# A change to a kernel

A Trainium2 kernel in raw Bass. Each change is traced through the code before it is run; then its result is given, and at the end why.

## The inputs

From the reference program:

~~~python
D_MODEL = 2048
BATCH = 1
SEQ = 512
DEPTH = 1
DEC_BATCH = 8
DEC_SEQ = 16
PAST_LEN = 256
CHUNK = 64
GLA_HEADS = 4
GLA_DK = D_MODEL // 2
GLA_DV = D_MODEL
GLA_DK_HEAD = GLA_DK // GLA_HEADS
GLA_DV_HEAD = GLA_DV // GLA_HEADS
GLA_GATE_RANK = 16
GLA_GATE_NORM = 16.0
CONV_CH = D_MODEL // 2
CONV_WIDTH = 31
PEER_HEADS = 8
PEER_NKEYS = 128
PEER_EXPERTS = PEER_NKEYS * PEER_NKEYS
PEER_DQ = 256
PEER_DQ_HALF = PEER_DQ // 2
PEER_TOPK = 16
PEER_BLOCK = 128
EPS = 1e-6
IN_WIDTHS = (GLA_DK, GLA_DK, GLA_DV, GLA_DV, GLA_GATE_RANK, 2 * CONV_CH, D_MODEL, D_MODEL)
D_IN = GLA_DK * 2 + GLA_DV * 2 + GLA_GATE_RANK + 2 * CONV_CH + 2 * D_MODEL
kernel_name = 'hybrid_gla_conformer_peer_stream_step'
_drawn_inputs = setup_inputs
def setup_inputs(seed: int = 0) -> dict:
    key = jax.random.key(seed)
    ks = jax.random.split(key, 32)
    D = D_MODEL
    L = DEPTH
    def nrm(k, shape, s):
        return jax.random.normal(k, shape, jnp.float32) * s
    return {
        'x_prompt': nrm(ks[0], (BATCH, SEQ, D), 1.0),
        'x_sample': nrm(ks[1], (DEC_BATCH, DEC_SEQ, D), 1.0),
        'state_gla': nrm(ks[2], (L, DEC_BATCH, GLA_HEADS, GLA_DK_HEAD, GLA_DV_HEAD), 0.1),
        'cache_conv': nrm(ks[3], (L, DEC_BATCH, CONV_WIDTH - 1, CONV_CH), 0.5),
        'c_prompt': nrm(ks[4], (BATCH, D), 1.0),
        'c_sample': nrm(ks[5], (DEC_BATCH, D), 1.0),
        'w_ada': nrm(ks[6], (L, D, 6 * D), 0.5 * D ** -0.5),
        'b_ada': nrm(ks[7], (L, 6 * D), 0.02),
        'g_pre_mix': 1.0 + nrm(ks[8], (L, D), 0.02),
        'g_post_mix': 1.0 + nrm(ks[9], (L, D), 0.02),
        'w_in': nrm(ks[10], (L, D, D_IN), D ** -0.5),
        'w_alpha_up': nrm(ks[11], (L, GLA_GATE_RANK, GLA_DK), GLA_GATE_RANK ** -0.5),
        'b_alpha': nrm(ks[12], (L, GLA_DK), 0.1),
        'g_gla_out': 1.0 + nrm(ks[13], (L, GLA_DV_HEAD), 0.02),
        'w_gla_o': nrm(ks[14], (L, GLA_DV, D), GLA_DV ** -0.5),
        'w_dw': nrm(ks[15], (L, CONV_WIDTH, CONV_CH), CONV_WIDTH ** -0.5),
        'b_dw': nrm(ks[16], (L, CONV_CH), 0.02),
        'g_conv_ln': 1.0 + nrm(ks[17], (L, CONV_CH), 0.02),
        'b_conv_ln': nrm(ks[18], (L, CONV_CH), 0.02),
        'w_conv_o': nrm(ks[19], (L, CONV_CH, D), CONV_CH ** -0.5),
        'w_out': nrm(ks[20], (L, D, D), D ** -0.5),
        'g_pre_ffn': 1.0 + nrm(ks[21], (L, D), 0.02),
        'g_post_ffn': 1.0 + nrm(ks[22], (L, D), 0.02),
        'w_pq': nrm(ks[23], (L, D, PEER_HEADS * PEER_DQ), D ** -0.5),
        'k_sub1': nrm(ks[24], (L, PEER_NKEYS, PEER_DQ_HALF), PEER_DQ_HALF ** -0.5),
        'k_sub2': nrm(ks[25], (L, PEER_NKEYS, PEER_DQ_HALF), PEER_DQ_HALF ** -0.5),
        'u_exp': nrm(ks[26], (L, PEER_EXPERTS, D), D ** -0.5),
        'v_exp': nrm(ks[27], (L, PEER_EXPERTS, D), 0.25),
    }
def setup_inputs(seed=0):
    import zlib
    import numpy as np
    out = dict(_drawn_inputs(seed))
    spreads = {}
    factors = {'g_gla_out': 2.719, 'b_conv_ln': 2.904, 'g_post_ffn': 8.0}
    for name, (base, spread) in spreads.items():
        noise = np.random.default_rng([zlib.crc32(name.encode()), seed]).standard_normal(out[name].shape)
        drawn = base * np.exp(spread * noise) if base else spread * noise
        out[name] = __import__('jax').numpy.asarray(drawn.astype(out[name].dtype))
    for name, factor in factors.items():
        out[name] = (out[name] * factor).astype(out[name].dtype)
    return out
~~~

## The kernel

This version passes the check below. Parts that the changes do not touch are left out, as marked.

~~~python
from contextlib import ExitStack, contextmanager
import numpy as np
import concourse.bass as bass
from concourse import mybir
F32 = mybir.dt.float32
F32R = mybir.dt.float32r
U32 = mybir.dt.uint32
ALU = mybir.AluOpType
ACT = mybir.ActivationFunctionType
AX = mybir.AxisListType
P = 128
D = 2048
NP_TOK = 512
STREAMS = 8
ST_TOK = 16
NTOK = NP_TOK + STREAMS * ST_TOK
TT = NTOK // P
TP = NP_TOK // P
KD = D // P
NSEQ = 1 + STREAMS
# ... lines 21 to 24 left out
DK = HEADS * DKH
DV = HEADS * DVH
RANK = 16
# ... lines 28 to 35 left out
EPS = 1e-6
GATE_NORM = 16.0
NCOL = 512
QK = 4
QPC = KD // QK
C_Q, C_K, C_V, C_R = 0, DK, 2 * DK, 2 * DK + DV
# ... lines 42 to 46 left out
K_ID, K_CUMP, K_RESTP, K_CUMS, K_RESTS, K_ONES, K_IOTA = (P * n for n in range(7))
# ... lines 48 to 50 left out
K_END = K_TOK + TT
ND = 3
DN = ND * P
GT = tuple(range(ND, TT))
UNIT = 1024
# ... lines 56 to 75 left out
        self.eng, self.sem, self.base, self.n = eng, sem, 0, 0
# ... lines 77 to 83 left out
        self.outer, self.before = (self.base, self.n), self.base + self.n
# ... lines 85 to 93 left out
def _build(nc, a, stack):
    stage_sems = []
    def sem(name):
        stage_sems.append(nc.alloc_semaphore(name))
        return stage_sems[-1]
    @contextmanager
    def stage():
        before = len(stage_sems)
# ... lines 102 to 108 left out
    def sb(st, name, shape, dt=F32):
        return st.enter_context(nc.sbuf_tensor(name, shape, dt))
# ... lines 111 to 115 left out
    d_o = dram("d_o", (NTOK, DV))
    d_mb, d_m, d_mix = (dram(n, (NTOK, D)) for n in ("d_mb", "d_m", "d_mix"))
# ... lines 118 to 122 left out
    kc = sb(stack, "kc", [P, K_END])
    area = -(-nc.sbuf_base // 32) * 32
    sb(stack, "act_area", [P, 2 * TT * KD * P])
    half = 4 * TT * KD * P
    act_hi = nc.alloc_sbuf_tensor_at("act_hi", [P, TT, KD, P], F32R, offset=area)
    act_lo = nc.alloc_sbuf_tensor_at("act_lo", [P, TT, KD, P], F32R, offset=area + half)
# ... lines 129 to 132 left out
    ps = stack.enter_context(nc.psum_tensor("ps", [P, 8, NCOL], F32))
    ident = kc[:, K_ID:K_ID + P]
# ... lines 135 to 138 left out
    acc_done = sem("acc_done")
    bank_free = sem("bank_free")
    s_const = sem("s_const")
    l_act, l_dve, l_pool = sem("l_act"), sem("l_dve"), sem("l_pool")
    t_ready = sem("t_ready")
    t_taken = sem("t_taken")
# ... lines 145 to 152 left out
    def load_quarter(sp, c, q, src):
        sp.wait_ge(w_split, c * QPC + (q + 1))
        sp.dma_start(w_in_st[:, q], src).then_inc(w_landed[q], 16)
    def split_hi(act, c, q, sums):
        act.wait_ge(w_landed[q], c * 16 + 16)
        if q == 1:
            act.wait_ge(acc_done, sums)
        else:
            act.wait_ge(w_used, c * (QPC - 1) + max(q, 1))
        act.activation(w_hi[:, q % 2], w_in_st[:, q], ACT.Copy).then_inc(w_hi_done, 1)
    def split_lo(dve, c, q):
        dve.wait_ge(w_hi_done, c * QPC + (q + 1))
        dve.tensor_tensor(w_lo[:, q % 2], w_in_st[:, q], w_hi[:, q % 2].bitcast(F32),
                          ALU.subtract).then_inc(w_split, 1)
    def product(pe, out, lhs, rhs, first, last):
        pe.matmul(out, lhs[0], rhs[0], start=first, stop=False)
        pe.matmul(out, lhs[0], rhs[1], start=False, stop=False)
        return pe.matmul(out, lhs[1], rhs[0], start=False, stop=last)
    def multiply_chunk(pe, c, g, quarters=QPC, q0=0, between=None):
        for q in range(quarters):
            pe.wait_ge(w_split, c * QPC + (q0 + q + 1 + QPC))
            for t in range(TT):
                if q == 0:
                    pe.wait_ge(bank_free, g * TT + (t + 1))
                for kk in range(QK):
                    k = q * QK + kk
                    at = (slice(None), t, k)
                    mm = product(pe, ps[:, t], (act_hi[at], act_lo[at]),
                                 (w_hi[:, (q0 + q) % 2, kk], w_lo[:, (q0 + q) % 2, kk]),
                                 k == 0, k == quarters * QK - 1)
                if q == quarters - 1:
                    mm.then_inc(acc_done, 1)
            if q < quarters - 1:
                mm.then_inc(w_used, 1)
            if between:
                between(q)
# ... lines 189 to 215 stand in the diff
        def _(act):
# ... lines 217 to 225 stand in the diff
            lk.mark(dve.memset(c_hi[:].bitcast(F32), 0.0))
            lk.mark(dve.memset(c_lo[:].bitcast(F32), 0.0))
            dve.wait_ge(s_csig, 1)
            lk.mark(dve.tensor_tensor(c_in[:], c_in[:], c_sig[:], ALU.mult))
            lk.sync()
            lk.mark(dve.tensor_copy(c_hi[:, :, 0:NSEQ], c_in[:]))
            lk.sync()
# ... lines 233 to 270 stand in the diff
    t_count = [0]
    def transpose_group(pe, G, g, src):
        pe.wait_ge(t_taken, G + 1)
        for j in range(4):
            mm = pe.transpose(ps[:, 4 + g, j * P:(j + 1) * P], src[:, j * P:(j + 1) * P], ident)
        mm.then_inc(t_ready, 1)
    def take_hi(act, G, g, t):
        act.wait_ge(t_ready, G + 1)
        act.activation(act_hi[:, bass.ds(t, 1), 4 * g:4 * g + 4].rearrange("p o j n -> p (o j n)"),
                       ps[:, 4 + g], ACT.Copy).then_inc(t_hi, 1)
    def take_lo(dve, G, g, t):
        dve.wait_ge(t_hi, G + 1)
        dve.tensor_tensor(act_lo[:, bass.ds(t, 1), 4 * g:4 * g + 4].rearrange("p o j n -> p (o j n)"),
                          ps[:, 4 + g],
                          act_hi[:, bass.ds(t, 1), 4 * g:4 * g + 4].rearrange("p o j n -> p (o j n)").bitcast(F32),
                          ALU.subtract).then_inc(t_taken, 1)
    def norm_stage(name, src, col_shift, col_scale, g_row, G0, credit, residual=None):
        with stage() as (st, block):
# ... lines 289 to 292 left out
            g9 = ht[0:NSEQ]
# ... lines 294 to 386 left out
            if residual is not None:
                @block.gpsimd
                def _(pool):
                    pool.sem_inc(xr_free, 1)
                    with pool.Fori(0, TT) as t:
                        pool.wait_ge(s_x2, t * 4 + 4)
                        pool.sem_inc(store_gate, 1)
                        pool.dma_start(d_x2[bass.ds(t * P, P), :], xt[:]).then_inc(s_kept, 16)
                        pool.wait_ge(h_ready, t * 4 + 6)
                        pool.sem_inc(store_gate, 1)
                        pool.dma_start(d_h2[bass.ds(t * P, P), :], ht[:]).then_inc(s_kept, 16)
# ... lines 398 to 400 left out
            def _(pe):
                pe.wait_ge(s_gain, 1 if residual is None else 2)
                with pe.Fori(0, TT) as t:
# ... lines 404 to 410 left out
                    for g in range(4):
                        cols = slice(g * NCOL, (g + 1) * NCOL)
                        pe.wait_ge(h_ready, t * 4 + (g + 1))
                        pe.matmul(ps[:, g % 2], rowsel[:], gain[:, cols], start=True, stop=True).then_inc(e_ready, 1)
                        pe.matmul(ps[:, 2 + g % 2], rowsel[:], shift[:, cols], start=True, stop=True).then_inc(e_ready, 1)
# ... lines 416 to 423 stand in the diff
    c_u0 = c_v0 + DV // NCOL
    c_r0 = c_u0 + 2 * (CC // NCOL)
    c_g0 = c_r0 + DV // NCOL
    c_end2 = c_g0 + 2 * D // NCOL
    ln_scope = main_scope.enter_context(ExitStack())
# ... lines 429 to 432 left out
    at = np.cumsum([0, NTOK, HIST + NP_TOK, STREAMS * (HIST + ST_TOK), NP_TOK, NTOK - NP_TOK, TAPS + 1]).tolist()
# ... lines 434 to 439 left out
    with stage() as (st, block):
# ... lines 441 to 443 left out
        w_alpha = sb(st, "w_alpha_sb", [RANK + 1, NCOL])
# ... lines 445 to 450 left out
        s_wal = sem("s_wal")
# ... lines 452 to 460 left out
        outs_v = 2 * NHALF
        outs_u = outs_v + DV // NCOL
        outs_r = outs_u + CC // NCOL
        outs_g = outs_r + DV // NCOL
        NE = 2 * TT + 1
        NM = TT + NE
        def acc_before(c):
            return (c - NA) * TT + acc_base
# ... lines 469 to 479 stand in the diff
                with sp.Fori(0, n) as i:
                    for q in range(QPC):
                        load_quarter(sp, i + c0, q, rows(a["w_in"], i * NCOL + col, q))
            load_chunks(c_v0, DV // NCOL, C_V)
            with sp.Fori(0, CC // NCOL) as i:
                for n, col in enumerate((C_G, C_A)):
                    for q in range(QPC):
                        load_quarter(sp, i * 2 + (c_u0 + n), q, rows(a["w_in"], i * NCOL + col, q))
# ... lines 488 to 490 left out
        def _(pool):
# ... lines 492 to 494 left out
            def store(g, dst, col, outs):
                for t in range(TT):
                    pool.wait_ge(bank_free, g * TT + (TT + t + 1))
                    pool.sem_inc(store_gate, 1)
                    pool.dma_start(dst[t * P:(t + 1) * P, bass.ds(col, NCOL)], ob[:, t]).then_inc(s_ob[t], 16)
# ... lines 500 to 538 left out
        def _(pe):
            pe.wait_ge(s_lrs, 2)
            for k in range(KD):
                for n0, n1, bank in ((0, TP, 5), (TP, TT, 6)):
                    mm = product(pe, ps[0:RANK, bank, 0:(n1 - n0) * P], (lr_hi[:, k], lr_lo[:, k]),
# ... lines 544 to 546 left out
            def small(i, n):
# ... lines 548 to 553 left out
                if n < TT:
                    mm = pe.matmul(small_bank(n), zlr[:, n * P:(n + 1) * P], w_alpha[:], start=True, stop=True)
                elif n < NM - 1:
# ... lines 557 to 559 left out
                    mm = pe.matmul(small_bank(n), kc[:, at:at + P], la[:, t], start=True, stop=True)
                else:
                    for j in range(QK):
                        for t in range(TT):
                            w, at = (2, K_INDP) if t < TP else (STREAMS, K_INDS)
                            c0 = j * (2 * TP + STREAMS) + 2 * t
                            mm = pe.matmul(small_bank(n)[:, c0:c0 + w], la[:, t, j * P:(j + 1) * P],
# ... lines 567 to 576 left out
            with pe.Fori(0, CT) as i:
                def turn_u(q):
                    if q == 0:
                        pe.wait_ge(s_cin, i * 48 + 48)
                        for t in range(TT):
                            mm = pe.transpose(ps[:, 5 + t // 4, t % 4 * P:t % 4 * P + P], u_in[:, t], ident)
                        mm.then_inc(s_ut, 1)
                multiply_chunk(pe, i + c_g0, i + (c_g0 - NA), between=turn_u)
        def take(act, g, outs, func, dst=None):
# ... lines 586 to 591 left out
        def _(act):
# ... lines 593 to 595 left out
            act.activation(lr_hi[:], lr_st, ACT.Copy).then_inc(s_lrs, 1)
            act.wait_ge(s_zlr, 1)
            act.wait_ge(s_zcopy, 1)
            act.activation(zlr[0:RANK, 0:NP_TOK], ps[0:RANK, 5], ACT.Copy).then_inc(s_zcopy, 1)
            act.activation(zlr[0:RANK, NP_TOK:NTOK], ps[0:RANK, 6, 0:NTOK - NP_TOK], ACT.Copy).then_inc(s_zcopy, 1)
            def small(i, n):
                act.wait_ge(m_ready, i * NM + (n + 1))
                src = small_bank(n)
                if n < TT:
# ... lines 605 to 609 left out
                    act.activation(s, s, ACT.Ln, bias=1.0).then_inc(s_soft, 1)
                elif n < NM - 1:
                    t, rest = (n - TT) // 2, (n - TT) % 2
                    if rest:
                        act.activation(e_rest[:, t], src, ACT.Exp, scale=1.0 / GATE_NORM).then_inc(m_free, 1)
                    else:
                        act.wait_ge(kout_free, i * TT + TT)
                        lk.mark(act.activation(e_pos[:, t], src, ACT.Exp, scale=1.0 / GATE_NORM))
                        act.activation(e_neg[:, t], src, ACT.Exp, scale=-1.0 / GATE_NORM).then_inc(m_free, 1)
                else:
                    act.wait_ge(decay_free, i + 1)
                    lk.mark(act.activation(decay[:].rearrange("p j n -> p (j n)"),
                                           src[:, 0:QK * (2 * TP + STREAMS)], ACT.Exp, scale=1.0 / GATE_NORM))
# ... lines 623 to 629 stand in the diff
                    split_hi(act, i * 2 + (c_q0 + q // QPC), q % QPC, i * (2 * TT) + acc_base)
                    for n in AFTER[q - 1]:
                        small(i, n)
                for q in range(1, QPC + 1):
                    split_hi(act, i * 2 + (c_q0 + 1 + q // QPC), q % QPC, i * (2 * TT) + (acc_base + TT))
                lk.leave_step()
            lk.leave(NHALF)
            def splits(c, g):
                for q in range(1, QPC):
                    split_hi(act, c, q, g * TT + acc_base)
                split_hi(act, c + 1, 0, acc_base)
            def take_chunks(c0, n, func, outs0):
# ... lines 642 to 652 left out
            def gates_and_u(i, last):
# ... lines 654 to 658 left out
                act.activation(full_s[:, :, HIST:HIST + ST_TOK],
                               ps[:, 6, 0:P].rearrange("p (j n) -> p j n", j=STREAMS), ACT.Copy).then_inc(s_full, 1)
# ... lines 661 to 668 left out
        def _(dve):
# ... lines 670 to 672 left out
            dve.tensor_tensor(lr_lo[:], lr_st, lr_hi[:].bitcast(F32), ALU.subtract).then_inc(s_lrs, 1)
            def small(i, n):
                if n < TT:
                    dve.wait_ge(s_soft, i * TT + (n + 1))
                    dve.scalar_tensor_tensor(out=la[:, n], in0=small_bank(n), scalar=0.0, in1=la[:, n],
                                             op0=ALU.min, op1=ALU.subtract).then_inc(la_done, 1)
            def splits(c):
# ... lines 680 to 686 stand in the diff
                    split_lo(dve, i * 2 + (c_q0 + q // QPC), q % QPC)
                    for n in AFTER[q - 1]:
                        small(i, n)
                dve.wait_ge(m_free, i * NE + (NE + 1))
                for t in range(TT):
                    dve.wait_ge(acc_done, i * (2 * TT) + (acc_base + t + 1))
                    dve.wait_ge(ob_free, i * (2 * TT) + (t + 1))
                    dve.scalar_tensor_tensor(out=ob[:, t], in0=ps[:, t], scalar=DKH ** -0.5, in1=e_pos[:, t],
                                             op0=ALU.mult, op1=ALU.mult).then_inc(bank_free, 1)
                splits(i * 2 + (c_q0 + 1))
                for t in range(TT):
                    dve.wait_ge(acc_done, i * (2 * TT) + (acc_base + TT + t + 1))
                    dve.wait_ge(ob_free, i * (2 * TT) + (TT + t + 1))
                    lk.mark(dve.tensor_tensor(ob[:, t], ps[:, t], e_neg[:, t], ALU.mult))
                    dve.tensor_tensor(e_pos[:, t], ps[:, t], e_rest[:, t], ALU.mult).then_inc(bank_free, 1)
# ... lines 702 to 705 left out
            with dve.Fori(0, CC // NCOL) as i:
# ... lines 707 to 709 left out
                for t in range(TT):
                    dve.wait_ge(acc_done, (g + 1) * TT + (acc_base + t + 1))
                    dve.wait_ge(ob_free, (i + outs_u) * TT + (t + 1))
                    dve.tensor_tensor(ob[:, t], ps[:, t], sg[:, t], ALU.mult).then_inc(bank_free, 1)
# ... lines 714 to 755 left out
    with stage() as (st, block):
# ... lines 757 to 759 left out
        mean, rstd = xw[:, 0:NTOK], xw[:, NTOK:2 * NTOK]
# ... lines 761 to 789 left out
        def _(pe):
            for part, ready in enumerate((None, s_sq)):
                for k in range(CT):
                    if ready is not None:
                        pe.wait_ge(ready, k + 1)
                    src = y_all[:, k] if part == 0 else sq[:, k % 2]
                    for n0, n1, bank in ((0, NP_TOK, 5 - part * 4), (NP_TOK, NTOK, 6 - part * 4)):
                        mm = pe.matmul(ps[:, bank, 0:n1 - n0], kc[:, K_ONES:K_ONES + P], src[:, n0:n1],
# ... lines 798 to 808 left out
        def _(act):
# ... lines 810 to 819 left out
            for k in range(CT):
                act.wait_ge(s_norm, k + 1)
                act.activation(y_all[:, k], y_all[:, k], ACT.Silu, scale=lnp[:, 0, k:k + 1],
                               bias=lnp[:, 1, k:k + 1]).then_inc(s_silu, 1)
# ... lines 824 to 887 left out
    with stage() as (st, block):
        NS = 3
# ... lines 890 to 996 left out
        def _(pe):
            pe.sem_inc(tile_pe, 3)
            pe.wait_ge(s_zero, 2)
            def turn(h, t):
                pe.wait_ge(s_in[t], h * 80 + 80)
                pe.wait_ge(tr_taken, h * TT + (t + 1))
                for n in range(2):
                    for k in range(2):
                        c0 = (2 * n + k) * P
                        mm = pe.transpose(ps[:, 0, c0:c0 + P], qk[:, t % NS, n, k * P:(k + 1) * P], ident)
                mm.then_inc(tr_ready, 1)
            def update(h, u, slot):
                pe.wait_ge(k_ready, h * NU + (u + 1))
                pe.wait_ge(ds_taken, h * NU + (u + 3))
                for k in range(2):
                    mm = pe.matmul(ps[:, 4 + 2 * (u % 2) + k], k_rows[:, u % 4, k * P:(k + 1) * P], vt[:, slot],
                                   start=True, stop=True)
                mm.then_inc(ds_ready, 1)
            with pe.Fori(0, HEADS) as h:
                turn(h, 0)
                for t in range(TT):
                    slot, o = t % NS, ps[:, 2 + t % 2]
                    pe.wait_ge(tr_taken, h * TT + (t + 2))
                    for k in range(2):
                        mm = pe.matmul(ps[:, 1, 0:P], k_t[:, slot, k], diag(t, k), start=k == 0, stop=k == 1)
# ... lines 1022 to 1039 left out
                    mm = pe.matmul(o, att[:, slot], vt[:, slot], start=first, stop=t == TP)
# ... lines 1041 to 1044 left out
                    else:
# ... lines 1046 to 1048 left out
                        for k in range(2):
                            mm = pe.matmul(o, q_diag[:, t % 2, k, P:2 * P], state[:, 1, k], start=False,
# ... lines 1051 to 1084 left out
        def _(dve):
# ... lines 1086 to 1109 left out
            with dve.Fori(0, HEADS) as h:
                lk.enter(h, NU + TT)
                dve.wait_ge(s_dec, h * 16 + 16)
                for t in range(TT):
                    dve.wait_ge(at_ready, h * TT + (t + 1))
                    at = K_CUMP if t < TP else K_CUMS
                    dve.tensor_tensor(att[:, t % NS], ps[:, 1, 0:P], kc[:, at:at + P], ALU.mult).then_inc(at_taken, 1)
# ... lines 1117 to 1121 left out
                    dve.tensor_scalar(ss[:, t, 1:2], ss[:, t, 0:1], 1.0 / DVH, EPS, ALU.mult, ALU.add).then_inc(s_ms, 1)
                    dve.wait_ge(s_sd, h * TT + (t + 1))
                    lk.mark(dve.reciprocal(ss[:, t, 3:4], ss[:, t, 2:3]))
                    lk.sync()
                    dve.wait_ge(r_ready, h * TT + (t + 1))
                    dve.wait_ge(o_free, h * TT + (t + 1))
                    dve.scalar_tensor_tensor(out=o_sb[:, t % NS], in0=ps[:, 2 + t % 2], scalar=ss[:, t, 3:4],
                                             in1=rt[:, t % NS], op0=ALU.mult, op1=ALU.mult).then_inc(post_done, 1)
                    if t == TP:
                        for j in range(STREAMS):
# ... lines 1132 to 1138 stand in the diff
            ob = sb(st, name + "_ob", [P, TT, NCOL])
            s_x = [sem(f"{name}_x{g}") for g in range(4)]
            ob_free, s_gate = sem(name + "_obfree"), sem(name + "_gate")
            s_ob = [sem(f"{name}_ob{t}") for t in range(TT)]
            if gated:
                gt = sb(st, name + "_gt", [P, TT, NCOL])
                mt = sb(st, name + "_mt", [P, TT, NCOL])
            @block.sync
            def _(sp):
                for q in range(QPC):
                    load_quarter(sp, c0, q, rows(weight, 0, q))
                if src is not None:
                    with sp.Fori(0, TT) as t:
                        for g in range(4):
                            sp.wait_ge(t_taken, t * 4 + (G0 + g + 1))
                            sp.dma_start(xt[:, g], src[bass.ds(t * P, P), g * NCOL:(g + 1) * NCOL]).then_inc(s_x[g], 16)
# ... lines 1155 to 1158 left out
            def _(pool):
                pool.sem_inc(ob_free, TT)
                with pool.Fori(0, n_ch) as i:
                    for t in range(TT):
                        pool.wait_ge(bank_free, (i + g0) * TT + (TT + t + 1))
                        pool.sem_inc(store_gate, 1)
                        pool.dma_start(dst[t * P:(t + 1) * P, bass.ds(i * NCOL, NCOL)], ob[:, t]).then_inc(s_ob[t], 16)
# ... lines 1166 to 1169 left out
            def _(pe):
                if src is not None:
                    with pe.Fori(0, TT) as t:
                        for g in range(4):
                            pe.wait_ge(s_x[g], t * 16 + 16)
                            transpose_group(pe, t * 4 + (G0 + g), g, xt[:, g])
                    pe.wait_ge(t_taken, G0 + 4 * TT + 4)
                with pe.Fori(0, n_ch) as i:
# ... lines 1178 to 1183 stand in the diff
                        for g in range(4):
                            take_hi(act, t * 4 + (G0 + g), g, t)
                def step(i, last):
                    for q in range(1, QPC):
                        split_hi(act, i + c0, q, (i + g0) * TT + acc_base)
                        if q == 1 and gated:
                            act.wait_ge(bank_free, (i + g0) * TT + TT)
                            for t in range(TT):
                                tile = (slice(t * P, (t + 1) * P), bass.ds(i * NCOL, NCOL))
# ... lines 1193 to 1196 left out
                    if not gated:
                        for t in range(TT):
                            act.wait_ge(acc_done, (i + g0) * TT + (acc_base + t + 1))
                            act.wait_ge(ob_free, i * TT + (t + 1))
                            act.activation(ob[:, t], ps[:, t], ACT.Copy).then_inc(bank_free, 1)
# ... lines 1202 to 1205 left out
            def _(dve):
# ... lines 1207 to 1212 left out
                def step(i, last):
# ... lines 1214 to 1217 left out
                    if gated:
                        dve.wait_ge(s_gate, i * (32 * TT) + 32 * TT)
                        for t in range(TT):
                            dve.wait_ge(acc_done, (i + g0) * TT + (acc_base + t + 1))
                            dve.wait_ge(ob_free, i * TT + (t + 1))
                            lk.mark(dve.tensor_tensor(ob[:, t], ps[:, t], gt[:, t], ALU.mult))
                            lk.sync()
                            dve.tensor_tensor(ob[:, t], ob[:, t], mt[:, t], ALU.add).then_inc(bank_free, 1)
                with dve.Fori(0, n_ch - 1) as i:
                    if gated:
                        lk.enter(i, TT)
                    step(i, False)
                    if gated:
                        lk.leave_step()
                if gated:
                    lk.leave(n_ch - 1)
# ... lines 1234 to 1240 stand in the diff
    norm_stage("n2", d_mix, 3 * D, 4 * D, a["g_pre_ffn"], t_groups, False, residual=a["x"])
    t_groups += 4 * TT
    project_stage("pq", a["w_pq"], d_q, c_o0 + 2 * n_ch, g_o0 + 2 * n_ch)
    main_scope.close()
    idx_all = sb(stack, "idx_all", [P, TT * SLOTS + TOPK], U32)
    wt_all = sb(stack, "wt_all", [P, TT * SLOTS])
    put_all = sb(stack, "put_all", [P, TT * SLOTS], U32)
    lk = link(None, "dve")
    route(nc, a, stage, sem, sb, kc, ps, (idx_all, wt_all, put_all), d_q, d_mod, d_post, d_wT, lk)
    experts(nc, a, stage, sem, sb, ps, (idx_all, wt_all, put_all), act_hi, act_lo, area, d_post, d_wT, d_g, d_x2, d_h2)
def put_weights(pool, d_wT, put_all, wt_all, n, s_put):
    return pool.indirect_dma_start(
        out=d_wT.rearrange("c p n -> (c p n)").unsqueeze(1),
        out_offset=bass.IndirectOffsetOnAxis(ap=put_all[:, n:n + 1], axis=0),
        in_=wt_all[:, n:n + 1], in_offset=None, compute_op=ALU.add).then_inc(s_put, 16)
def route(nc, a, stage, sem, sb, kc, ps, route_sb, d_q, d_mod, d_post, d_wT, lk):
    idx_all, wt_all, put_all = route_sb
    ident = kc[:, K_ID:K_ID + P]
    NH = 2 * PH
    with stage() as (st, block):
# ... lines 1261 to 1313 left out
        def _(pe):
            pe.wait_ge(s_keys, 16)
            with pe.Fori(0, TT) as t:
                pe.wait_ge(s_q, t * 16 + 16)
                for g in range(4):
                    pe.wait_ge(q_taken, t * 4 + (g + 1))
                    for j in range(4):
                        mm = pe.transpose(ps[:, 4 + g, j * P:(j + 1) * P], qt[:, 4 * g + j], ident)
                    mm.then_inc(q_turned, 1)
                pe.wait_ge(sc_copied, t * 4 + 4)
                for g in range(4):
                    pe.wait_ge(q_taken, t * 4 + (g + 5))
                    for j in range(4):
                        mm = pe.matmul(ps[:, g, j * P:(j + 1) * P], q_t[:, 4 * g + j], keys[:, j % 2], start=True,
# ... lines 1328 to 1426 left out
def experts(nc, a, stage, sem, sb, ps, route_sb, act_hi, act_lo, area, d_post, d_wT, d_g, d_x2, d_h2):
    idx_all, wt_all, put_all = route_sb
    half = 4 * TT * KD * P
    spare = 4 * ND * KD * P
    NG = len(GT)
    NS = NG * SLOTS
# ... lines 1433 to 1436 left out
    DEPTH = 4
    RING = 4
# ... lines 1439 to 1443 left out
    c_hi = at_sb("cx_hi", [P, DEPTH, DN], F32R, offset=area + 4 * 4 * 2 * DN)
    c_lo = at_sb("cx_lo", [P, DEPTH, DN], F32R, offset=area + 4 * 4 * 3 * DN)
    f_sum = at_sb("f_sum", [P, ND, D], F32, offset=area + half)
    with stage() as (st, block):
# ... lines 1448 to 1469 left out
        x_in = [sem(f"x_x{t}") for t in range(TT)]
        p_in = [sem(f"x_p{g}") for g in range(2)]
        s_ss, s_ms, s_sd, s_rs, s_f, y_done, s_y = (sem("x_" + n) for n in ("ss", "ms", "sd", "rs", "f", "y", "out"))
        x_rows = [u_ring[:, t % RING] if t < RING else v_ring[:, 0] for t in range(TT)]
# ... lines 1474 to 1476 left out
        def _(sp):
# ... lines 1478 to 1484 left out
            for n in range(N):
                if n >= 3:
                    sp.wait_ge(lo_done, n - 2)
                if n < NU:
                    src = a["u_turned"][n // 2, :, n % 2 * UNIT:(n % 2 + 1) * UNIT]
                else:
                    m = n - NU
                    c, col = m % NKEY, m // NKEY * UNIT
                    src = a["v_exp"][c * P:(c + 1) * P, col:col + UNIT]
# ... lines 1494 to 1557 left out
        def _(pe):
# ... lines 1559 to 1562 left out
            with pe.Fori(0, NU // DEPTH) as i:
                for j in range(DEPTH):
# ... lines 1565 to 1568 left out
                    for kk in range(KD // 2):
                        k = j % 2 * (KD // 2) + kk
                        at = slice(kk * P, (kk + 1) * P)
                        mm = both(ps[:, bank, 0:DN], (w_hi[:, j, at], w_lo[:, j, at]),
                                  (act_hi[:, 0:ND, k], act_lo[:, 0:ND, k]), k == 0, k == KD - 1)
                    mm.then_inc(pe_used, 1)
            def four(n0, first, last):
                for j in range(DEPTH):
                    pe.wait_ge(lo_done, n0 + (j + 1))
                    pe.wait_ge(clo_done, n0 + (j + 1 - NU))
                    for t in range(ND):
                        for half_bank in range(2):
# ... lines 1581 to 1583 left out
                            mm = both(ps[:, 2 + 2 * t + half_bank], (c_hi[:, j, at], c_lo[:, j, at]),
# ... lines 1585 to 1653 left out
        def _(dve):
# ... lines 1655 to 1670 left out
            for n in range(N):
# ... lines 1672 to 1680 left out
                if n % 2 == 0:
# ... lines 1682 to 1684 left out
                    dve.scalar_tensor_tensor(out=u_ring[:, s % RING], in0=u_ring[:, s % RING], scalar=1.0,
                                             in1=h_rows[s // SLOTS][:], op0=ALU.mult, op1=ALU.mult,
                                             accum_out=dots[:, s:s + 1]).then_inc(dotted, 1)
# ... lines 1688 to 1691 left out
            dve.tensor_tensor(c_lo[:, m % DEPTH], gob[:, m % 3], c_hi[:, m % DEPTH].bitcast(F32),
                              ALU.subtract).then_inc(clo_done, 1)
            for s in range(NS - LAG, NS):
                add_slot(s)
            for i, t in enumerate(order):
                dve.wait_ge(s_ss, i + 1)
                dve.tensor_scalar(ss[:, t, 1:2], ss[:, t, 0:1], 1.0 / D, EPS, ALU.mult, ALU.add).then_inc(s_ms, 1)
            dve.wait_ge(s_sd, 1)
            dve.reciprocal(ss[:, :, 3], ss[:, :, 2]).then_inc(s_rs, 1)
            dve.wait_ge(s_rs, 1)
            for i, t in enumerate(order):
                g = 1 if t == TP else 0
                dve.wait_ge(p_in[g], 16 * STREAMS if g else 16)
                dve.scalar_tensor_tensor(out=f_rows[t], in0=f_rows[t], scalar=ss[:, t, 3:4], in1=h_rows[g][:],
                                         op0=ALU.mult, op1=ALU.mult).then_inc(s_f, 1)
                dve.wait_ge(x_in[t], 16)
                dve.wait_ge(s_f, i + 1)
                dve.tensor_tensor(x_rows[t], x_rows[t], f_rows[t], ALU.add).then_inc(y_done, 1)
def layout(inp):
    f = {k: np.asarray(v) for k, v in inp.items()}
    k, spread = constants()
    c = np.concatenate([f["c_prompt"], f["c_sample"]], 0)
    by_key2 = [f[n][0].reshape(NKEY, NKEY, D).transpose(1, 0, 2) for n in ("u_exp", "v_exp")]
# ... lines 1715 to 1721 stand in the diff
        "g_gla_out": f["g_gla_out"],
        "g_post_mix": f["g_post_mix"], "g_pre_ffn": f["g_pre_ffn"], "g_post_ffn": f["g_post_ffn"],
        "taps": np.concatenate([f["w_dw"][0].T, f["b_dw"].T], 1),
        "cacheT": np.ascontiguousarray(f["cache_conv"][0].transpose(2, 0, 1)),
        "cache": f["cache_conv"][0],
        "lnp": np.stack([f["g_conv_ln"][0].reshape(CT, P).T, f["b_conv_ln"][0].reshape(CT, P).T], 1),
        "w_conv_o": f["w_conv_o"][0], "w_gla_o": f["w_gla_o"][0], "w_out": f["w_out"][0], "w_pq": f["w_pq"][0],
        "state": f["state_gla"].reshape(STREAMS, DK, DVH),
        "w_alpha": np.concatenate([f["w_alpha_up"][0], f["b_alpha"]], 0),
        "keys": np.stack([f["k_sub1"][0].T, f["k_sub2"][0].T], 1),
        "u_exp": by_key2[0].reshape(NKEY * NKEY, D), "v_exp": by_key2[1].reshape(NKEY * NKEY, D),
# ... lines 1733 to 1758 left out
~~~

## The check

Each version is built for the chip and then run in the instruction-level simulator with its race detector on. The run must end, and the outputs must be finite and agree with the reference within bounds. A version can fail by a data race, a semaphore race, a deadlock, NaN or inf, wrong values, a read of memory that it has not written, or a refusal by the build. The simulator fills memory that was never written with NaN and refuses most reads of bytes that still belong to an earlier tile.

## Change 1, to the kernel above

~~~diff
--- before.py
+++ after.py
@@ -189,27 +189,54 @@
     def rows(w, col, q):
         return w[q * QK * P:(q + 1) * QK * P, bass.ds(col, NCOL)].rearrange("(k p) n -> p k n", p=P)
     NA = 6 * D // NCOL
+    GROUPS = 4 * TT
+    x_rows = nc.alloc_sbuf_tensor_at("n1_rows", [P, TT, D], F32, offset=area)
+    x_t = nc.alloc_sbuf_tensor_at("n1_turned", [P, TT, KD, P], F32, offset=area + half)
     with stage() as (st, block):
         c_in = sb(st, "c_in", [P, KD, NSEQ])
         c_sig = sb(st, "c_sig", [P, KD, NSEQ])
         c_hi = sb(st, "c_hi", [P, KD, NSEQ + 1], F32R)
         c_lo = sb(st, "c_lo", [P, KD, NSEQ + 1], F32R)
         mod = sb(st, "mod", [NSEQ, 6 * D])
+        g9 = sb(st, "n1_g9", [NSEQ, D])
+        mod_t = sb(st, "mod_t", [P, 2, KD, 10])
+        nss = sb(st, "n1_ss", [P, 4, TT])
         s_c, s_b, s_csplit, s_modout = sem("s_c"), sem("s_b"), sem("s_csplit"), sem("s_modout")
-        s_csig = sem("s_csig")
-        mod_read = sem("mod_read")
+        s_csig, mod_read = sem("s_csig"), sem("mod_read")
+        s_g9, x_in = sem("n1_g9"), [sem(f"n1_x{t}") for t in range(TT)]
+        x_squared, x_var, x_std, x_rstd, x_scaled = (
+            sem("n1_" + n) for n in ("squared", "var", "std", "rstd", "scaled"))
+        xt_ready, xt_taken = sem("n1_turned"), sem("n1_taken")
+        gain_done, mt_ready, mt_taken = sem("n1_gain"), sem("n1_mtready"), sem("n1_mttaken")
+        h_prompt, h_sample, h_hi = sem("n1_prompt"), sem("n1_sample"), sem("n1_hi")
+        SCALE0, TURN0, MT, AFF0 = 7, 8, 10, 14
+        def affine_ks(c):
+            return range(2 * (c - AFF0), 2 * (c - AFF0) + 2) if AFF0 <= c < AFF0 + KD // 2 else ()
         @block.sync
         def _(sp):
             sp.dma_start(c_in[:], a["cT"]).then_inc(s_c, 16)
-            with sp.Fori(0, NA) as c:
+            for c in range(NA):
                 for q in range(QPC):
-                    load_quarter(sp, c, q, rows(a["w_ada"], c * NCOL, q))
+                    load_quarter(sp, c, q, a["w_ada"][c * QPC + q])
+            for q in range(QPC):
+                load_quarter(sp, NA, q, rows(a["w_in"], C_Q, q))
         @block.gpsimd
         def _(pool):
             pool.dma_start(kc[:], a["consts"]).then_inc(s_const, 16)
             pool.dma_start(mod[:], a["b_ada"].broadcast_to([NSEQ, 6 * D])).then_inc(s_b, 16)
+            for t in range(TT):
+                pool.dma_start(x_rows[:, t], a["x"][t * P:(t + 1) * P, :]).then_inc(x_in[t], 16)
+            pool.dma_start(g9[:], a["g_pre_mix"].broadcast_to([NSEQ, D])).then_inc(s_g9, 16)
             pool.wait_ge(s_const, 16)
-            pool.wait_ge(mod_read, NA + 1)
+            pool.wait_ge(mt_taken, 1)
+            pool.wait_ge(xt_taken, GROUPS)
+            for k in range(KD):
+                rows_k = x_t[:, TP, k].rearrange("p (j n) -> p j n", j=STREAMS)
+                by_stream = [mod_t[:, m, k, 1:NSEQ].unsqueeze(2).broadcast_to([P, STREAMS, ST_TOK]) for m in range(2)]
+                pool.tensor_tensor(rows_k, rows_k, by_stream[1], ALU.mult).then_inc(h_sample, 1)
+                pool.wait_ge(h_sample, 2 * k + 1)
+                pool.tensor_tensor(rows_k, rows_k, by_stream[0], ALU.add).then_inc(h_sample, 1)
+            pool.wait_ge(mod_read, NA)
             pool.dma_start(d_mod, mod[:]).then_inc(s_modout, 16)
             pool.wait_ge(s_modout, 16)
         @block.scalar
@@ -217,9 +244,39 @@
             act.sem_inc(w_split, QPC)
             act.wait_ge(s_c, 16)
             act.activation(c_sig[:], c_in[:], ACT.Sigmoid).then_inc(s_csig, 1)
-            with act.Fori(0, NA) as c:
+            def extras(c):
+                if c < TT:
+                    act.wait_ge(x_in[c], 16)
+                    act.activation(x_t[:, c].rearrange("p k n -> p (k n)"), x_rows[:, c], ACT.Square,
+                                   accum_out=nss[:, 0, c:c + 1]).then_inc(x_squared, 1)
+                if c == TT + 1:
+                    act.wait_ge(x_var, 1)
+                    act.activation(nss[:, 2], nss[:, 1], ACT.Sqrt).then_inc(x_std, 1)
+                t = c - SCALE0
+                if 0 <= t < TT:
+                    act.wait_ge(x_rstd, 1)
+                    act.activation(x_rows[:, t], x_rows[:, t], ACT.Copy, scale=nss[:, 3, t:t + 1]).then_inc(x_scaled, 1)
+                t = c - TURN0 - 1
+                if 0 <= t < TT:
+                    for g in range(4):
+                        act.wait_ge(xt_ready, 4 * t + g + 1)
+                        act.activation(x_t[:, t, 4 * g:4 * g + 4].rearrange("p k n -> p (k n)"), ps[:, 4 + g],
+                                       ACT.Copy).then_inc(xt_taken, 1)
+                for k in affine_ks(c):
+                    if k == 0:
+                        act.wait_ge(mt_taken, 1)
+                        act.wait_ge(xt_taken, GROUPS)
+                    act.activation(x_t[:, 0:TP, k], x_t[:, 0:TP, k], ACT.Identity, scale=mod_t[:, 1, k, 0:1],
+                                   bias=mod_t[:, 0, k, 0:1]).then_inc(h_prompt, 1)
+                for k in affine_ks(c):
+                    act.wait_ge(h_prompt, k + 1)
+                    act.wait_ge(h_sample, 2 * k + 2)
+                    act.activation(act_hi[:, :, k], x_t[:, :, k], ACT.Copy).then_inc(h_hi, 1)
+            for c in range(NA):
                 for q in range(QPC):
                     split_hi(act, c, q, c + 1)
+                extras(c)
+            split_hi(act, NA, 0, 0)
         @block.vector
         def _(dve):
             lk = link(dve, "dve")
@@ -233,38 +290,72 @@
             dve.tensor_tensor(c_lo[:, :, 0:NSEQ], c_in[:], c_hi[:, :, 0:NSEQ].bitcast(F32),
                               ALU.subtract).then_inc(s_csplit, 1)
             dve.wait_ge(s_b, 16)
+            def add_chunk(c):
+                dve.wait_ge(acc_done, c + 2)
+                m = mod[:, c * NCOL:(c + 1) * NCOL]
+                dve.tensor_tensor(m, m, ps[0:NSEQ, c % 2], ALU.add).then_inc(mod_read, 1)
+            def extras(c):
+                if c == TT:
+                    dve.wait_ge(x_squared, TT)
+                    dve.tensor_scalar(nss[:, 1], nss[:, 0], 1.0 / D, EPS, ALU.mult, ALU.add).then_inc(x_var, 1)
+                if c == TT + 1:
+                    dve.wait_ge(x_std, 1)
+                    dve.reciprocal(nss[:, 3], nss[:, 2]).then_inc(x_rstd, 1)
+                if c == MT - 1:
+                    dve.wait_ge(s_g9, 16)
+                    dve.wait_ge(mod_read, 8)
+                    dve.scalar_tensor_tensor(out=mod[:, D:2 * D], in0=mod[:, D:2 * D], scalar=1.0, in1=g9[:],
+                                             op0=ALU.add, op1=ALU.mult).then_inc(gain_done, 1)
+                if c == MT + 1:
+                    dve.wait_ge(mt_ready, 1)
+                    dve.tensor_copy(mod_t[:].rearrange("p m k s -> p (m k) s")[:, :, 0:NSEQ],
+                                    ps[:, 2, 0:2 * KD * 10].rearrange("p (m s) -> p m s", s=10)[:, :, 0:NSEQ]
+                                    ).then_inc(mt_taken, 1)
+                for k in affine_ks(c - 1):
+                    dve.wait_ge(h_hi, k + 1)
+                    dve.tensor_tensor(act_lo[:, :, k], x_t[:, :, k], act_hi[:, :, k].bitcast(F32), ALU.subtract)
             split_lo(dve, 0, 0)
-            with dve.Fori(0, NA - 1) as c:
+            for c in range(NA):
                 for q in range(1, QPC):
                     split_lo(dve, c, q)
                 split_lo(dve, c + 1, 0)
-                dve.wait_ge(acc_done, c + 2)
-                m = mod[:, bass.ds(c * NCOL, NCOL)]
-                dve.tensor_tensor(m, m, ps[0:NSEQ, 0], ALU.add).then_inc(mod_read, 1)
-            for q in range(1, QPC):
-                split_lo(dve, NA - 1, q)
-            dve.wait_ge(acc_done, NA + 1)
-            m = mod[:, (NA - 1) * NCOL:NA * NCOL]
-            dve.tensor_tensor(m, m, ps[0:NSEQ, 0], ALU.add).then_inc(mod_read, 1)
+                add_chunk(c)
+                extras(c)
         @block.tensor
         def _(pe):
             pe.sem_inc(w_used, 1)
             pe.sem_inc(acc_done, 1)
             pe.sem_inc(bank_free, TT)
-            pe.sem_inc(mod_read, 1)
             pe.wait_ge(s_csplit, 1)
-            with pe.Fori(0, NA) as c:
+            pe.wait_ge(s_const, 16)
+            for c in range(NA):
                 for q in range(QPC):
                     pe.wait_ge(w_split, c * QPC + (q + 1 + QPC))
-                    if q == 0:
-                        pe.wait_ge(mod_read, c + 1)
+                    if q == 0 and c > 1:
+                        pe.wait_ge(mod_read, c - 1)
                     for kk in range(QK):
                         k = q * QK + kk
-                        mm = product(pe, ps[0:NSEQ + 1, 0], (c_hi[:, k], c_lo[:, k]),
+                        mm = product(pe, ps[0:NSEQ + 1, c % 2], (c_hi[:, k], c_lo[:, k]),
                                      (w_hi[:, q % 2, kk], w_lo[:, q % 2, kk]), k == 0, k == KD - 1)
                     if q < QPC - 1:
                         mm.then_inc(w_used, 1)
                 mm.then_inc(acc_done, 1)
+                t = c - TURN0
+                if 0 <= t < TT:
+                    pe.wait_ge(x_scaled, t + 1)
+                    for g in range(4):
+                        if t > 0:
+                            pe.wait_ge(xt_taken, 4 * (t - 1) + g + 1)
+                        for j in range(4):
+                            mm = pe.transpose(ps[:, 4 + g, j * P:(j + 1) * P],
+                                              x_rows[:, t, (4 * g + j) * P:(4 * g + j + 1) * P], ident)
+                        mm.then_inc(xt_ready, 1)
+                if c == MT:
+                    pe.wait_ge(gain_done, 1)
+                    for m in range(2 * KD):
+                        mm = pe.transpose(ps[:, 2, 10 * m:10 * m + NSEQ], mod[:, m * P:(m + 1) * P],
+                                          kc[0:NSEQ, K_ID:K_ID + NSEQ])
+                    mm.then_inc(mt_ready, 1)
     chunks = NA
     sums = 0
     acc_base = 1 + NA
@@ -416,8 +507,7 @@
                     for g in range(4):
                         pe.wait_ge(h_ready, t * 4 + (g + 3))
                         transpose_group(pe, t * 4 + (G0 + g), g, ht[:, g * NCOL:(g + 1) * NCOL])
-    norm_stage("n1", a["x"], 0, D, a["g_pre_mix"], 0, True)
-    t_groups = 4 * TT
+    t_groups = 0
     NHALF = DK // NCOL
     c_q0 = NA
     c_v0 = c_q0 + 2 * NHALF
@@ -469,11 +559,12 @@
         @block.sync
         def _(sp):
             sp.dma_start(lr_st, a["w_in"][:, C_LR:C_LR + RANK].rearrange("(k p) n -> p k n", p=P)).then_inc(s_lr, 16)
-            with sp.Fori(0, NHALF) as i:
+            for i in range(NHALF):
                 sp.wait_ge(m_free, i * NE + 1)
-                sp.dma_start(w_alpha[:], a["w_alpha"][:, bass.ds(i * NCOL, NCOL)]).then_inc(s_wal, 16)
+                sp.dma_start(w_alpha[:], a["w_alpha"][:, i * NCOL:(i + 1) * NCOL]).then_inc(s_wal, 16)
                 for q in range(QPC):
-                    load_quarter(sp, i * 2 + c_q0, q, rows(a["w_in"], i * NCOL + C_Q, q))
+                    if i > 0:
+                        load_quarter(sp, i * 2 + c_q0, q, rows(a["w_in"], i * NCOL + C_Q, q))
                 for q in range(QPC):
                     load_quarter(sp, i * 2 + (c_q0 + 1), q, rows(a["w_in"], i * NCOL + C_K, q))
             def load_chunks(c0, n, col):
@@ -623,7 +714,6 @@
                     lk.sync()
                     act.sem_inc(decay_ready, 1)
                     act.sem_inc(m_free, 1)
-            split_hi(act, c_q0, 0, acc_base)
             with act.Fori(0, NHALF) as i:
                 lk.enter(i, 2 * TT + TT + 1)
                 for q in range(1, QPC + 1):
@@ -680,7 +770,6 @@
                 for q in range(1, QPC):
                     split_lo(dve, c, q)
                 split_lo(dve, c + 1, 0)
-            split_lo(dve, c_q0, 0)
             with dve.Fori(0, NHALF) as i:
                 lk.enter(i, TT)
                 for q in range(1, QPC + 1):
@@ -1132,7 +1221,7 @@
                             update(h, NCI + j)
                 lk.leave_step()
             lk.leave(HEADS)
-    def project_stage(name, weight, dst, c0, g0, src=None, G0=0, gated=False):
+    def project_stage(name, weight, dst, c0, g0, src=None, G0=0, gated=False, credit=False):
         n_ch = D // NCOL
         with stage() as (st, block):
             xt = sb(st, name + "_x", [P, 4, NCOL])
@@ -1178,6 +1267,8 @@
                     multiply_chunk(pe, i + c0, i + g0)
             @block.scalar
             def _(act):
+                if credit:
+                    act.sem_inc(t_taken, 4)
                 split_hi(act, c0, 0, acc_base)
                 if src is not None:
                     with act.Fori(0, TT) as t:
@@ -1234,7 +1325,7 @@
                 step(n_ch - 1, True)
     n_ch = D // NCOL
     c_o0, g_o0 = c_cv0 + N_CV, g_cv0 + 2 * N_CV
-    project_stage("yo", a["w_gla_o"], d_m, c_o0, g_o0, src=d_o, G0=t_groups, gated=True)
+    project_stage("yo", a["w_gla_o"], d_m, c_o0, g_o0, src=d_o, G0=t_groups, gated=True, credit=True)
     t_groups += 4 * TT
     project_stage("mo", a["w_out"], d_mix, c_o0 + n_ch, g_o0 + n_ch, src=d_m, G0=t_groups)
     t_groups += 4 * TT
@@ -1715,7 +1806,8 @@
     return {
         "x": np.concatenate([f["x_prompt"].reshape(NP_TOK, D), f["x_sample"].reshape(NTOK - NP_TOK, D)], 0),
         "cT": np.ascontiguousarray(c.T.reshape(KD, P, NSEQ).transpose(1, 0, 2)),
-        "w_ada": f["w_ada"][0], "b_ada": f["b_ada"],
+        "w_ada": f["w_ada"][0].reshape(QPC, QK, P, 6 * D // NCOL, NCOL).transpose(3, 0, 2, 1, 4).reshape(-1, P, QK, NCOL),
+        "b_ada": f["b_ada"],
         "consts": k, "spread": spread,
         "g_pre_mix": f["g_pre_mix"],
         "w_in": f["w_in"][0],
~~~

### Trace

1. Hunks in order.
 - First-stage allocations: `x_rows` at `area`, `x_t` at `area + half`, plus `g9`, `mod_t`, `nss` and new semaphores.
 - SP: unrolled, reads the repacked `w_ada`, then loads chunk NA (w_in, C_Q).
 - Pool: loads x tiles and g9, applies the sample affine on `x_t[:, TP, k]`; `mod_read` wait is NA.
 - ACT: `extras` (square, sqrt, scale, evacuate banks 4-7, prompt affine, hi split), then `split_hi(NA,0)`.
 - DVE: `add_chunk` on bank `c % 2`, `extras` (var, reciprocal, gain, `mod_t` copy, act_lo), `split_lo(NA,0)`.
 - PE: alternating banks 0/1, x transposes in banks 4-7, mod transposes in bank 2.
 - Stage n1 removed, `t_groups = 0`; the main stage skips the first load and first split; project_stage gains `credit`; layout of `w_ada`.

2. Overlays. half = 4·5·16·128 = 40960 bytes. `x_rows` is 5·2048·4 = 40960, exactly act_hi. `x_t` is 40960, exactly act_lo, with the same [TT, KD, P] layout. No spill from one into the other.

3. Weight repack. `reshape(QPC, QK, P, 24, NCOL).transpose(3,0,2,1,4)` gives [24, 4, P, QK, NCOL], so index `c*QPC+q` is [P, QK, NCOL] with row q·512 + k·128 + p. That is what `rows` produced, and column c·512 + n agrees.

4. Chunk pipeline, NA = 24. `w_used` starts at 1 and gains 3 per chunk. `split_hi(24,0)` waits 24·3+1 = 73 = 1+72: met. `load_quarter(24,q)` waits w_split 97..100, which are splits (23,0)..(23,3) given the 4 of credit. `split_lo(24,0)` waits w_hi_done 97, given by the ACT split after its loop. It stands in DVE trip 23 ahead of `add_chunk(23)`, and ACT's split waits neither on that add nor on chunk 23's acc_done, since q is 0: no cycle.

5. PSUM accumulation banks. Chunk c waits `mod_read >= c-1` for c > 1. Chunk 2 needs 1, so bank 0 has been read; chunk 23 needs 22, so chunk 21's bank 1 has been read. `add_chunk(c)` waits acc_done c+2 = one credit plus c+1 chunks. DVE reads one bank while PE writes the other, so the Trainium skill's PSUM collision (same bank and quadrant) is not met. Pool waits mod_read 24, right now that the credit is gone.

6. Do the extras close a cycle? DVE reaches extras(c) only after `split_lo(c+1,0)`, hence after ACT extras(c). So ACT extras(c) may depend only on DVE extras below c.
 - c=5: DVE waits x_squared 5, given by ACT trips 0..4. c=6: ACT waits x_var (DVE 5) and gives x_std; DVE 6 gives x_rstd. c=7..11: ACT scales.
 - PE c=8..12 waits x_scaled 1..5, from ACT 7..11. ACT 9..13 waits xt_ready from PE 8..12. PE c=9 waits xt_taken g+1 from ACT 9, which needs only PE 8 and the splits of chunk 9, already fed.
 - DVE 9 gives gain_done before PE 10 asks. DVE 11 waits mt_ready from PE 10. ACT 14 waits mt_taken and xt_taken 20, both earlier.
 No cycle appears.

7. Normalisation data. Square writes junk in `x_t[:, c]`; the copies at 9..13 overwrite it, ordered by x_squared → x_var → x_std → x_rstd → x_scaled → xt_ready. The in-place scale of x_rows follows the same chain. nss rows 0,1,2,3 each have one writer, awaited by its reader. The skill warns that one engine's read after write needs a semaphore: the affine waits xt_taken 20, the hi copy waits h_prompt k+1, and the gain waits mod_read 8, which covers chunks 4..7, columns D..2D.

8. Mod transposes. `[9,128]` against a 9×9 identity gives [128,9] at columns 10m, m=0..31, up to 320 of 512 in bank 2. Column 9 of each ten is unwritten, and both copy slices stop at NSEQ=9. m < 16 is the shift, m ≥ 16 is (1+scale)·g. The affine uses index 1 as scale and 0 as bias: correct. Streams 1..8 apply to 8×16 tokens: correct.
   d_mod now holds the gain in D:2D. The printed norm stage n2 names 3D and 4D, so the changed columns served only n1.

9. Affine overlap. ACT writes tiles 0..3 and Pool tile 4 of each k, disjoint. Pool's second operation waits 2k+1; ACT hi waits h_sample 2k+2. At k=15, c=21: 32 increments, met. act_hi overwrites x_rows, last read by PE before xt_ready 20, which ACT has awaited. DVE writes act_lo over x_t with identical addresses after h_hi k+1, in trips 15..22, all 16 ks. The act_lo write has no increment, but later DVE splits increment w_split, awaited by PE at chunk 23, and the skill calls VectorE strict FIFO.

10. Operands. Pool touches SBUF only. The scales are [P,1] fp32 pointers. Transposes write fp32 PSUM. DVE's gain has both SBUF inputs starting at partition 0.

11. Main stage. Chunk 24 is loaded and its quarter 0 split already. ACT q=1 waits w_landed[1] 24·16+16 and acc_done 25 = 1+24: met. Quarters 1..3 may still be in flight at the stage end, but their readers wait on w_landed. SP's chunk 25 load waits for splits of chunk 24; i=1 loads its own C_Q quarters. Counts agree.

12. Removed n1 held the t_taken credit. In yo, G0=0: SP and PE wait 1..4 first, and `act.sem_inc(t_taken, 4)` supplies them; DVE adds 20, and PE's final wait is G0+24 = 24. t_ready and t_hi start at 0 with G=0. The next stage uses G0=20 and waits from 21: met.

13. Space. Area 81920, presumably weight buffers 32768+16384+16384, mod 49152, c tensors 2432, new tensors 8192+1280+80: 208592 bytes before kc. kc is at least about 3.6 KB, giving near 212.2 KB against about 212,800. kc's width and the weight buffer allocations are in lines left out, so the sum cannot be finished; it is close.

14. Forecast. No order, count or value fault was found. The riskiest access is the in-place act_lo over x_t, closed by `dve.wait_ge(h_hi, k + 1)` behind `act.wait_ge(h_sample, 2 * k + 2)`. The residual doubt is the tight space sum of step 13. The version is expected to pass.

Verdict before the run: it passes the check (chance of passing: 80 in 100).

### Result

The version passed the check. It also gave the right result on a Trainium2 chip.

## Why change 1 passed

A near version deadlocked:

~~~text
DeadlockException: Deadlock detected!
simulate(): machine quiescent with 18 timeline(s) still parked — deadlock:
  core 0 I-114: parked on SemWait { wait: SyncWait { sync_type: semaphore, id: 105, ant_name: Some("w_split"), wait_mode: sem_ge_imm, wait_value: Some(29), wait_reg: None }, receive_overhead_ns: 0 }
  core 0 I-1363: parked on SemWait { wait: SyncWait { sync_type: semaphore, id: 105, ant_name: Some("w_split"), wait_mode: sem_ge_imm, wait_value: Some(29), wait_reg: None }, receive_overhead_ns: 12 }
[cut]
~~~

From that version to this one:

~~~diff
--- before.py
+++ after.py
@@ -210,5 +210,5 @@
         gain_done, mt_ready, mt_taken = sem("n1_gain"), sem("n1_mtready"), sem("n1_mttaken")
         h_prompt, h_sample, h_hi = sem("n1_prompt"), sem("n1_sample"), sem("n1_hi")
-        SCALE0, TURN0, MT, AFF0 = 6, 7, 10, 13
+        SCALE0, TURN0, MT, AFF0 = 7, 8, 10, 14
         def affine_ks(c):
             return range(2 * (c - AFF0), 2 * (c - AFF0) + 2) if AFF0 <= c < AFF0 + KD // 2 else ()
@@ -250,5 +250,5 @@
                     act.activation(x_t[:, c].rearrange("p k n -> p (k n)"), x_rows[:, c], ACT.Square,
                                    accum_out=nss[:, 0, c:c + 1]).then_inc(x_squared, 1)
-                if c == TT:
+                if c == TT + 1:
                     act.wait_ge(x_var, 1)
                     act.activation(nss[:, 2], nss[:, 1], ACT.Sqrt).then_inc(x_std, 1)
@@ -299,5 +299,5 @@
                     dve.wait_ge(x_squared, TT)
                     dve.tensor_scalar(nss[:, 1], nss[:, 0], 1.0 / D, EPS, ALU.mult, ALU.add).then_inc(x_var, 1)
-                if c == SCALE0:
+                if c == TT + 1:
                     dve.wait_ge(x_std, 1)
                     dve.reciprocal(nss[:, 3], nss[:, 2]).then_inc(x_rstd, 1)
~~~

The fragile place is the exchange between ACT and DVE inside the unrolled chunk loop. ACT runs `extras(c)` before it issues `split_hi` for chunk c+1. DVE runs its own `extras(c)` only after `split_lo(dve, c + 1, 0)`, which waits for that split. So of what DVE's `extras` give, ACT's `extras(c)` may wait only for what was given in an earlier trip. The code decides this.

The version keeps the distance: DVE gives `x_var` at c = 5, ACT takes the root at `if c == TT + 1:` (6), DVE gives `x_rstd` at 6, and ACT scales from `SCALE0` = 7.

The near version took the root at `if c == TT:`. ACT stood in trip 5 at `act.wait_ge(x_var, 1)`. DVE needed `w_hi_done` 25 for `split_lo(6, 0)`, and ACT gives that only after trip 5. `w_split` then stands at 4 + 24 = 28. The message fits: value 29 is what `load_quarter(7, 0)` waits for, 7·4 + 1, and what PE waits for at chunk 6, 6·4 + 5. The two parked instructions are likely these victims; the lines shown do not name the cycle's own waits.

Its `SCALE0` = 6 held a second cycle, on `x_rstd`, with the reciprocal also in trip 6 (not run alone).

The trace in hindsight. The forecast was right. Step 6 decided it: it stated that ACT's `extras(c)` may depend only on DVE extras below c, and ran x_var 5, x_std 6, x_rstd 6, scaling 7 to 11. That is exactly the order the near version broke. Step 13 rested on left-out lines for the weight buffers and the width of `kc`; its sum of 208592 bytes adds up, and the build's acceptance settles the doubt about space. Step 8's claim that the changed columns of `d_mod` served only n1 also leaned on unseen readers; the right outputs in the simulator and on the chip support it.

To carry over. When side work is threaded into a pipelined loop shared by two engines, find which engine does its side work for trip c before its own hand-over for trip c+1, which the other engine awaits ahead of its side work for trip c, and check that every wait of the leading engine's side work on the other's side work is met by an earlier trip of the other.
